# A change to a kernel

A Trainium2 kernel in raw Bass. Each change is traced through the code before it is run; then its result is given, and at the end why.

## The inputs

From the reference program:

~~~python
D_MODEL = 1024
BATCH = 1
SEQ = 1024
DEPTH = 1
DEC_BATCH = 1
DEC_SEQ = 32
PAST_LEN = 512
CHUNK = 64
HEAD_DIM = 64
FOX_HEADS = 8
SWA_HEADS = 8
SWA_KV_HEADS = 2
SWA_GROUP = SWA_HEADS // SWA_KV_HEADS
WINDOW = 128
WIN_CHUNKS = WINDOW // CHUNK
NUM_BUCKETS = 32
MAX_DISTANCE = 128
D_FF = 2816
CONV_W = 3
Q_BLOCK = 128
RMS_EPS = 1e-6
FORGET_BIAS_INIT = 3.0
FOX_W = FOX_HEADS * HEAD_DIM
SWA_W = SWA_HEADS * HEAD_DIM
SWA_KV_W = SWA_KV_HEADS * HEAD_DIM
IN_W = 3 * FOX_W + FOX_HEADS + SWA_W + 2 * SWA_KV_W + 2 * D_MODEL
SCALE = HEAD_DIM ** -0.5
kernel_name = 'hybrid_fox_swa_convffn_stream'
_drawn_inputs = setup_inputs
def setup_inputs(seed: int = 0) -> dict:
    key = jax.random.key(seed)
    ks = jax.random.split(key, 24)
    def nrm(k, shape, scale):
        return jax.random.normal(k, shape, jnp.float32) * scale
    return {
        'x_prompt': nrm(ks[0], (BATCH, SEQ, D_MODEL), 1.0),
        'x_sample': nrm(ks[1], (DEC_BATCH, DEC_SEQ, D_MODEL), 1.0),
        'cache_fox_k': nrm(ks[2], (DEPTH, DEC_BATCH, PAST_LEN, FOX_HEADS, HEAD_DIM), 1.0),
        'cache_fox_v': nrm(ks[3], (DEPTH, DEC_BATCH, PAST_LEN, FOX_HEADS, HEAD_DIM), 1.0),
        'cache_fox_logf': jax.nn.log_sigmoid(FORGET_BIAS_INIT + nrm(ks[4], (DEPTH, DEC_BATCH, PAST_LEN, FOX_HEADS), 1.0)),
        'cache_swa_k': nrm(ks[5], (DEPTH, DEC_BATCH, WINDOW, SWA_KV_HEADS, HEAD_DIM), 1.0),
        'cache_swa_v': nrm(ks[6], (DEPTH, DEC_BATCH, WINDOW, SWA_KV_HEADS, HEAD_DIM), 1.0),
        'state_ffn_conv': nrm(ks[7], (DEPTH, DEC_BATCH, CONV_W - 1, D_FF), 1.0),
        'rel_bias': nrm(ks[8], (NUM_BUCKETS, SWA_HEADS), 0.5),
        'norm_mix_pre': 1.0 + nrm(ks[9], (DEPTH, D_MODEL), 0.05),
        'norm_mix_post': 1.0 + nrm(ks[10], (DEPTH, D_MODEL), 0.05),
        'norm_ffn_pre': 1.0 + nrm(ks[11], (DEPTH, D_MODEL), 0.05),
        'norm_ffn_post': 1.0 + nrm(ks[12], (DEPTH, D_MODEL), 0.05),
        'w_in': nrm(ks[13], (DEPTH, D_MODEL, IN_W), D_MODEL ** -0.5),
        'fox_f_bias': FORGET_BIAS_INIT + nrm(ks[14], (DEPTH, FOX_HEADS), 0.5),
        'swa_sinks': nrm(ks[15], (DEPTH, SWA_HEADS), 0.5),
        'w_proj_fox': nrm(ks[16], (DEPTH, FOX_W, D_MODEL), FOX_W ** -0.5),
        'w_proj_swa': nrm(ks[17], (DEPTH, SWA_W, D_MODEL), SWA_W ** -0.5),
        'w_o': nrm(ks[18], (DEPTH, D_MODEL, D_MODEL), D_MODEL ** -0.5),
        'w_up': nrm(ks[19], (DEPTH, D_MODEL, 2 * D_FF), D_MODEL ** -0.5),
        'conv_w': nrm(ks[20], (DEPTH, CONV_W, D_FF), CONV_W ** -0.5),
        'conv_b': nrm(ks[21], (DEPTH, D_FF), 0.02),
        'w_down': nrm(ks[22], (DEPTH, D_FF, D_MODEL), D_FF ** -0.5),
    }
def setup_inputs(seed=0):
    import zlib
    import numpy as np
    out = dict(_drawn_inputs(seed))
    spreads = {}
    factors = {'swa_sinks': 8.0, 'conv_b': 4.812}
    for name, (base, spread) in spreads.items():
        noise = np.random.default_rng([zlib.crc32(name.encode()), seed]).standard_normal(out[name].shape)
        drawn = base * np.exp(spread * noise) if base else spread * noise
        out[name] = jnp.asarray(drawn.astype(out[name].dtype))
    for name, factor in factors.items():
        out[name] = (out[name] * factor).astype(out[name].dtype)
    return out
~~~

## The kernel

This version passes the check below. Parts that the changes do not touch are left out, as marked.

~~~python
import numpy as np
import concourse.bass as bass
from concourse import mybir
F32 = mybir.dt.float32
F32R = mybir.dt.float32r
ALU = mybir.AluOpType
ACT = mybir.ActivationFunctionType
AX = mybir.AxisListType
P = 128
D = 1024
KT = D // P
SEQ, DEC, PAST, WIN = 1024, 32, 512, 128
TOK = SEQ + DEC
NT = SEQ // P
HD = 64
HEADS = 8
PAIRS = HEADS // 2
# ... lines 18 to 21 left out
SCALE = HD ** -0.5
CH = TOK // 3
# ... lines 24 to 33 left out
SLABS = [("f", 0)]
for pair in range(PAIRS):
    if pair == 0:
        SLABS += [("fk", 0), ("fv", 0), ("fq", 0)]
    gate = 2 * pair + (pair > 0)
# ... lines 39 to 49 left out
SLAB = {name: n for n, name in enumerate(SLABS)}
# ... lines 51 to 56 left out
NRAW, NSPL = 2, 3
HB = TOK // 2
CB = HB // 2
# ... lines 60 to 62 left out
GAP = 2
# ... lines 64 to 66 left out
NOP, NRA, NRB, NIN = 4, 5, 6, 10
# ... lines 68 to 99 left out
def program(nc, x_prompt, x_sample, cache_fox_k, cache_fox_v, cache_fox_logf, cache_swa_k, cache_swa_v,
# ... lines 101 to 110 left out
    at = [(nc.sbuf_base + 63) // 64 * 64]
# ... lines 112 to 123 left out
    qs, _ = place("qs", [P, 2 * PAIRS, DEC])
# ... lines 125 to 127 left out
    raw, _ = place("raw", [P, NRAW, KT, P])
    ring_h, _ = place("ring_h", [P, NSPL, KT, P], F32R)
    ring_l, _ = place("ring_l", [P, NSPL, KT, P], F32R)
# ... lines 131 to 138 left out
    ktn, o2 = place("ktn", [P, TOK], offset=o_oth)
    vqn, o2 = place("vqn", [P, TOK], offset=o2 + 4 * TOK)
# ... lines 141 to 146 left out
    qsw, o_qf = place("qsw", [P, 4, SEQ], F32R)
# ... lines 148 to 202 left out
    wo = [place(f"wo{k}", [P, 2, D], F32R, offset=R1 + 8 * D * k)[0] for k in range(KT - 1)]
# ... lines 204 to 288 left out
    assert o2 + 4 * BLOCK <= o_t1f
# ... lines 290 to 298 left out
    bank = [nc.alloc_psum_tensor(f"bank{i}", [P, 512], F32) for i in range(8)]
    ident = cst[:, 0:P]
    sem = nc.alloc_semaphore
# ... lines 302 to 304 left out
    raw_in = [sem(f"raw_in{i}") for i in range(NRAW)]
    slab_split = sem("slab_split")
    x_in = [sem(f"x_in{i}") for i in range(NT + 1)]
    chunk_full = sem("chunk_full")
    freed_dve = sem("freed_dve")
# ... lines 310 to 326 left out
    hi_done = sem("hi_done")
    q_ready = sem("q_ready")
# ... lines 329 to 348 left out
    smp_cum = sem("smp_cum")
    gm_in = [sem("gm_in0"), sem("gm_in1")]
    gm2_in = [sem(f"gm2_in{i}") for i in range(4)]
    sig_done = sem("sig_done")
    m_ready = sem("m_ready")
    mf_out = [sem("mf_out0"), sem("mf_out1")]
# ... lines 355 to 360 stand in the diff
    mix_sq = sem("mix_sq")
    mix_free = sem("mix_free")
    x1_ready = sem("x1_ready")
    x1_out = [sem("x1_out0"), sem("x1_out1")]
    xt_in = [sem("xt_in0"), sem("xt_in1")]
    g_in = [sem("g_in0"), sem("g_in1")]
# ... lines 367 to 412 left out
    class Order:
        def __init__(self, eng, s):
            self.eng, self.s, self.v = eng, s, 0
        def link(self, ins):
            ins.then_inc(self.s, 1)
            self.v = self.v + 1
            self.eng.wait_ge(self.s, self.v)
        def mark(self, ins):
            ins.then_inc(self.s, 1)
# ... lines 422 to 428 left out
    def product_done(f, name, c):
        return len(PLAIN_ORDER) * PLAIN + 14 * (f - PLAIN) + 2 * PRODUCTS.index(name) + c + 1
# ... lines 431 to 488 left out
    def slab_chunks(n):
        return {"wf": 6, "ws": 6, "wo": 0}.get(SLABS[n][0], 3)
    first_chunk = [0]
    for n in range(S_FFN):
        first_chunk.append(first_chunk[-1] + slab_chunks(n))
    early = [(0, 0), (1, 0), (2, 0), (0, 1), (0, 2), (1, 1), (1, 2), (2, 1), (2, 2)]
    def position(n, c):
        return early.index((n, c)) if n < 3 else first_chunk[n] + c
    def slab_end(n):
        return max(position(n, c) for c in range(3)) + 1 if n < 3 else first_chunk[n + 1]
    owner = []
    for n in range(S_FFN):
        owner += ["act" if SLABS[n][0] == "gate" else "dve"] * slab_chunks(n)
    CHUNKS = len(owner)
    reads = {w: [sum(o == w for o in owner[:i]) for i in range(CHUNKS + 1)] for w in ("act", "dve")}
    freed = {"act": freed_act, "dve": freed_dve}
# ... lines 505 to 511 left out
    def fillers(p, s):
        if p == 0:
            i = s + 1
        elif p == 1:
            i = s - 1
        elif s in (-1, 3) or s > NU + 2:
# ... lines 518 to 523 left out
    SW_STEPS = 2 * NT + 4
    SW_CHUNKS = [(n, c) for n in range(SLAB["sq", 2], SLAB["gate", 15] + 1) for c in range(3)]
    SW_COUNT = [2 if s == NT else 1 for s in range(SW_STEPS)]
    assert sum(SW_COUNT) == len(SW_CHUNKS)
    def sw_fillers(s):
        i = sum(SW_COUNT[:s])
        return SW_CHUNKS[i:i + SW_COUNT[s]] if s >= 0 else []
# ... lines 531 to 546 left out
                at_unit.append(ti0)
                ti0 += len(halves(*UNITS[(s - 1) % NU][1:]))
    T_SMP = ti0
    row_turns = {i + k for pair_rows in at_row.values() for i in pair_rows for k in range(3)}
    T_SWA = T_SMP + 8 + 4
    SW_T = [(0 if qb else 1) for qb in range(NT)]
# ... lines 553 to 559 stand in the diff
    T_KW = SW_TI[KW_STEP - 1] - 1
    T_MIX = SW_TI[-1]
    S_FOX = PAIRS * PIECES
    S_SMP = S_FOX
    S_SW = S_SMP + 4
    U_SMP = PAIRS * NU
# ... lines 566 to 579 left out
    def cols(w, c, width=P):
        return w[:, :, c:c + width]
    def slab_source(n):
        name, i = SLABS[n]
        if name in ("wf", "ws"):
            w = w_proj_fox if name == "wf" else w_proj_swa
            return w[0].rearrange("(k p) c -> p k c", p=P)[:, :, 2 * P * i:2 * P * i + 2 * P]
        if name == "wo":
            return w_o[0][P * i:P * i + P, :]
        starts = dict(f=C_FF, fq=C_FQ, fk=C_FK, fv=C_FV, sq=C_SQ, sk=C_SK, sv=C_SV, gate=C_GA)
        if name == "gate" and i >= KT:
            return cols(win, C_GB + P * (i - KT))
        return cols(win, starts[name] + P * i)
    def raw_slot(n, like):
        r = raw[:, n % NRAW]
# ... lines 595 to 598 left out
    def kind(n):
        return "proj" if slab_chunks(n) == 6 else ("row" if SLABS[n][0] == "wo" else "col")
# ... lines 601 to 610 left out
    FW, FLOW = 64, 32
# ... lines 612 to 618 left out
    with nc.Block() as block:
        def flat(slot):
            return slot.rearrange("p k c -> p (k c)")
        @block.sync
        def _(sp):
            def load(n, count_expr, dst, src):
                sp.wait_ge(slab_split, count_expr)
                sp.dma_start(dst, src).then_inc(raw_in[n % NRAW], 16)
            def slab_load(n):
                wait(sp, slab_split, n - NRAW + 1)
                dst, src = raw_slot(n, kind(n)), slab_source(n)
                if n == S_F:
                    dst, src = dst[:, :, 0:FW], src[:, :, 0:FW]
                sp.dma_start(dst, src).then_inc(raw_in[n % NRAW], 16)
# ... lines 633 to 650 left out
            with nc.allow_non_contiguous_dma(reason="a few numbers"):
                for dst, src in loads:
                    sp.dma_start(dst, src).then_inc(setup_in, 16)
# ... lines 654 to 656 left out
            def up_load(f, j):
                n = S_FFN + 2 * f + j
                if f == 0:
                    sp.wait_ge(slab_split, n - NRAW + 1)
                elif f - 1 < PLAIN:
                    sp.wait_ge(slab_split, n - NRAW + 1)
                else:
                    sp.wait_ge(w_ready, blocks_made(f - 1, ("P2", "P4")[j]))
                sp.dma_start(raw[:, n % NRAW], cols(wup, j * FF + f * P)).then_inc(raw_in[n % NRAW], 16)
# ... lines 666 to 668 left out
            def down_load(name, x, k):
# ... lines 670 to 684 left out
                if name == "P1":
                    wait_room(sp, "raw_u" if k == 0 else "raw_v" if k == 1 else "P1" if k < 6 else "P6" if k < 10 else "P2")
                    dst = (a11 if x == "A" else w1)[k]
                elif x == "A21":
                    wait_room(sp, "P5" if k < 8 else "P3")
                    dst = a21[k]
                elif x == "A22":
                    wait_room(sp, "P4" if k < 8 else "P3")
                    dst = a22[k]
                elif x == "A":
                    j = HK * RING_A.index(name) + k
                    dst = ra[j % NRA]
# ... lines 697 to 701 left out
                else:
                    j = HK * RING_B.index(name) + k
                    dst = rb[j % NRB]
# ... lines 705 to 712 left out
                sp.dma_start(dst[:, :], src).then_inc(k_in[i % NIN], 16)
# ... lines 714 to 765 left out
        def weight_block(f, name):
            n = S_FFN + 2 * f
            ru, rv = flat(raw[:, n % NRAW]), flat(raw[:, (n + 1) % NRAW])
# ... lines 769 to 771 left out
        def slot(name):
# ... lines 773 to 775 left out
            return tuple(w[:, i // 2, 4 * (i % 2):4 * (i % 2) + 4, :] for w in (ring_h, ring_l))
        @block.gpsimd
        def _(pool):
            order = Order(pool, pool_seq)
            order.link(nc.gpsimd.memset(zero, 0.0))
            order.link(nc.gpsimd.memset(power, -0.5))
            def split(src, high, low):
                order.link(nc.gpsimd.tensor_tensor(high, src, zero.to_broadcast(list(src.shape)), ALU.add))
# ... lines 784 to 789 stand in the diff
                nc.gpsimd.tensor_tensor(stat[0:r, inv:inv + 1], stat[0:r, inv:inv + 1], power[0:r, :], ALU.pow
                                        ).then_inc(scale_ready, 1)
            def mix_scales(t):
                pool.wait_ge(mix_mean, t + 1)
                row_scale(rows(t), 5, 2)
                pool.wait_ge(mix_sq, 3 * t + 3)
                row_scale(rows(t), 12, 8)
            def pre_scales(tiles):
                for t in tiles:
                    pool.wait_ge(pre_sq, t + 1)
# ... lines 800 to 808 stand in the diff
                        high, src = ring_h[:, n, :, 0:FLOW], raw[:, n, :, 0:FLOW]
                        order.link(nc.gpsimd.tensor_tensor(high, src, zero.rearrange("p (k c) -> p k c", c=1)
                                                           .to_broadcast([P, KT, FLOW]), ALU.add))
                        nc.gpsimd.tensor_tensor(ring_h[:, n, :, FLOW:FLOW + HEADS], src[:, :, 0:HEADS],
                                                high[:, :, 0:HEADS].bitcast(F32), ALU.subtract).then_inc(slab_split, 1)
                    else:
# ... lines 815 to 817 left out
                else:
                    pool.wait_ge(wo_high, k + 1)
                    if k == KT - 1:
                        for e in range(2):
                            pool.wait_ge(m_sum, 3 * KT - 3 + e)
                            cols_e = slice(512 * e, 512 * e + 512)
                            nc.gpsimd.tensor_tensor(wo_last_l[e][:, :], flat(raw[:, n % NRAW])[:, cols_e],
                                                    wo_last_h[:, cols_e].bitcast(F32), ALU.subtract
                                                    ).then_inc(slab_split if e else wo_half, 1)
                        continue
                    nc.gpsimd.tensor_tensor(wo[k][:, 1, :], flat(raw[:, n % NRAW]), wo[k][:, 0, :].bitcast(F32),
                                            ALU.subtract).then_inc(slab_split, 1)
            for t in range(NT + 1):
                mix_scales(t)
                if t % 2 and t // 2 < 2:
                    n = S_FFN + t // 2
                    pool.wait_ge(raw_in[n % NRAW], 16 * (n // NRAW + 1))
                    pool.wait_ge(chunk_full, CHUNKS)
                    ring_split(n)
            def plain_slabs(f):
                for j in range(2):
                    n = S_FFN + 2 * f + j
                    pool.wait_ge(raw_in[n % NRAW], 16 * (n // NRAW + 1))
                    if n - NSPL >= S_FFN:
                        g, i = divmod(n - NSPL - S_FFN, 2)
                        pool.wait_ge(up_full, plain_done(g, (6, 7)[i]))
                    else:
                        pool.wait_ge(chunk_full, CHUNKS)
                    ring_split(n)
            def weight_sums(f):
                n = S_FFN + 2 * f
                for i in range(2):
                    pool.wait_ge(raw_in[(n + i) % NRAW], 16 * ((n + i) // NRAW + 1))
                ru, rv = flat(raw[:, n % NRAW]), flat(raw[:, (n + 1) % NRAW])
                order.link(nc.gpsimd.tensor_tensor(sw4[:, 0, :], rv[:, 0:512], rv[:, 512:1024], ALU.add))
                order.link(nc.gpsimd.tensor_tensor(sw4[:, 1, :], sw4[:, 0, :], ru[:, 0:512], ALU.subtract))
# ... lines 854 to 903 left out
        def _(pe):
# ... lines 905 to 912 left out
            def dense_chunk(n, c, k_tiles=KT, xh=ht_h, xl=ht_l, col=0, q=None):
                q = position(n, c) if q is None else q
                pe.wait_ge(slab_split, n + 1)
# ... lines 916 to 923 left out
                mm.then_inc(chunk_full, 1)
# ... lines 925 to 933 left out
            def dense_half(n, c, i):
                q = position(n, c)
                if i == 0:
                    pe.wait_ge(slab_split, n + 1)
# ... lines 938 to 942 left out
                if i:
                    mm.then_inc(chunk_full, 1)
            def forget_dense(c):
                q = position(S_F, c)
                pe.wait_ge(slab_split, S_F + 1)
# ... lines 948 to 954 left out
                mm.then_inc(chunk_full, 1)
# ... lines 956 to 1031 left out
            pe.wait_ge(freed_dve, reads["dve"][slab_end(SLAB["fk", 0])])
# ... lines 1033 to 1035 left out
            for p in range(PAIRS):
                for s in range(NU + 4 if p == LAST else NU):
# ... lines 1038 to 1046 left out
                    if p == 0 and s == 0:
                        pe.wait_ge(freed_dve, reads["dve"][slab_end(SLAB["fv", 0])])
                        row_tiles(vqn)
                    if s == K_ROWS[p]:
                        pe.wait_ge(freed_dve, reads["dve"][first_chunk[VALUES[p + 1]]])
                        row_tiles(ktn)
                    if s == V_ROWS[p]:
                        pe.wait_ge(freed_dve, reads["dve"][first_chunk[QUERIES[p + 1]]])
# ... lines 1055 to 1148 left out
            for s in range(SW_STEPS):
                if s == SMP_J:
                    sample_scores()
                elif s < len(SWU):
                    if s in Q_FIRST:
                        pe.wait_ge(q_ready, Q_FIRST[s])
# ... lines 1155 to 1169 left out
            for i in range(3 * KT):
# ... lines 1171 to 1174 left out
                pe.wait_ge(slab_split, n + 1)
                if i == 1:
                    pe.wait_ge(freed_act, reads["act"][first_chunk[S_WS]])
                    pe.wait_ge(freed_dve, reads["dve"][first_chunk[S_WS]])
# ... lines 1179 to 1183 left out
                mm.then_inc(chunk_full, 1)
# ... lines 1185 to 1190 left out
            for t in range(NT + 1):
                r = rows(t)
                pe.wait_ge(m_ready, M_FOX + 3 * (KT - 1) + min(2, (P * t + r - 1) // CH) + 1)
                if t == 1:
                    pe.wait_ge(m_ready, M_FOX + 3 * KT)
                for e in range(2):
                    wait(pe, mix_free, 2 * t + e - 5)
                    cols_e = slice(512 * e, 512 * e + 512)
                    for k in range(KT):
# ... lines 1200 to 1202 left out
                        elif t == 0 and (e == 0 or last):
                            pe.wait_ge(slab_split, SLAB["wo", k] + 1)
# ... lines 1205 to 1211 left out
            def plain_products(f):
                for i, (kind_, t, c) in enumerate(PLAIN_ORDER):
# ... lines 1214 to 1227 left out
                    pe.wait_ge(slab_split, n + 1)
# ... lines 1229 to 1358 left out
        def _(act):
            order = Order(act, act_seq)
            cp = ACT.Copy
            def copy(out, in_, scale=1.0):
                return nc.scalar.activation(out, in_, cp, scale=scale)
            act.dma_start(gbc[:, :], norm_mix_pre.to_broadcast([P, D])).then_inc(gbc_in, 16)
            act.dma_start(cst[:, :], consts).then_inc(ident_in, 16)
            def highs(i, outs):
                act.wait_ge(t_full, i + 1)
                for k, (o, b) in enumerate(outs(tbank(i))):
                    ins = copy(o, b)
                    if k == len(outs(tbank(i))) - 1:
                        ins.then_inc(t_high, 1)
# ... lines 1372 to 1376 left out
            def forget_lows(c):
                q = position(S_F, c)
                act.wait_ge(chunk_full, q + 1)
                copy(ls1[:, CH * c:CH * c + CH], bank[q % 3][FLOW:FLOW + HEADS, 0:CH]).then_inc(forget_low, 1)
# ... lines 1381 to 1399 left out
            def fold_low(v, w):
                act.wait_ge(pv_full, v + 1)
                wait(act, pv_free, v)
                copy(otmp[0:HD, 0:w], bank[7][HD:P, 0:w]).then_inc(pv_low, 1)
            def gate_store(i, c):
                j = 3 * i + c
                q = first_chunk[SLAB["gate", i]] + c
                act.wait_ge(chunk_full, q + 1)
                wait(act, gate_out[j % 2], 16 * (j // 2))
                copy(gst[:, j % 2, :], bank[q % 3][:, 0:CH]).then_inc(freed_act, 1)
                act.wait_ge(freed_act, reads["act"][q + 1])
                act.dma_start(d_gate[i][:, CH * c:CH * c + CH], gst[:, j % 2, :]).then_inc(gate_out[j % 2], 16)
            def query_highs(n, c, q_out, h0, sample):
                t0, w, d = split_tokens(c)
                q = first_chunk[n] + c
                act.wait_ge(chunk_full, q + 1)
# ... lines 1416 to 1419 left out
                copy(q_out[HD:P, h0 + 1, t0:t0 + w], b[HD:P, 0:w], SCALE).then_inc(hi_done, 1)
# ... lines 1421 to 1441 left out
            def head_keys(p, h, half):
                act.wait_ge(freed_dve, reads["dve"][slab_end(KEYS[p])])
                wait(act, s_full, (p - 1) * PIECES + BEFORE[HEAD_U * (h + 1)])
                ins = copy(kh[HD * half:HD * half + HD, h, :], ktn[HD * h:HD * h + HD, 0:SEQ])
                if half:
                    ins.then_inc(khi, 1)
            def head_queries(p, h):
                act.wait_ge(freed_dve, reads["dve"][first_chunk[QUERIES[p]] + 3])
# ... lines 1450 to 1453 left out
                copy(qf[HD * h:HD * h + HD, h, :], q[HD * h:HD * h + HD, 0:SEQ], SCALE).then_inc(qhi, 1)
            def head_values(p, h):
                act.wait_ge(kv_rows, 2 * p + 2)
                wait(act, pv_full, (p - 1) * V_PAIR + V_PAIR // 2 * (h + 1))
                copy(vhl[:, :, h, 0:HD], rowsn[:, 0:NT, HD * h:HD * h + HD]).then_inc(vhi, 1)
            def out_high(i):
                act.wait_ge(pv_free, V_PAIR * (i + 1))
                copy(ot_h[:, i, 0:SEQ], ot32[:, i, 0:SEQ]).then_inc(ot_high, 1)
            def sw_out_high(i):
                act.wait_ge(pv_free, V_SW + (NT if i < 2 else len(SWU)))
                copy(ot_h[:, i, 0:SEQ], ot32[:, i, 0:SEQ]).then_inc(ot_high, 1)
# ... lines 1465 to 1569 left out
            for c in range(3):
                query_highs(SLAB["sq", 1], c, qsw, 2, qs[:, PAIRS + 1, :])
# ... lines 1572 to 1582 left out
            for s in range(2):
                act.wait_ge(mf_out[s], 64)
            for dst, cache, new in ((kwn, cache_swa_k, sk_s), (vwn, cache_swa_v, sv_s)):
                act.dma_start(dst[:, 0, :], cache[0, 0].rearrange("t h d -> t (h d)")).then_inc(smp_in, 16)
                act.dma_start(dst[0:DEC, 1, :], new[0, 0, WIN - DEC:].rearrange("t h d -> t (h d)")).then_inc(smp_in, 16)
            for h in range(4):
# ... lines 1589 to 1605 stand in the diff
                    for k in range(sw_turns(j)):
                        highs(SW_TI[j] + k, lambda b: [(ptw_h[:, k, :], b[:, :])])
                if s >= 3 and SWU[s - 3]:
                    fold_low(V_SW + s - 3, 512)
                if s == SMP_J:
                    act.wait_ge(mx_ready, U_SW + SMP_J + 1)
# ... lines 1612 to 1615 left out
                elif s < len(SWU):
# ... lines 1617 to 1621 left out
                        x = p4[:, qb % 2, h, 0:w]
                        nc.scalar.activation(x, x, ACT.Exp, bias=att[:, 8 + a + h:9 + a + h],
                                             accum_out=att[:, 24 + a + h:25 + a + h])
                    nc.scalar.activation(att[:, 32 + a:36 + a], att[:, 16 + a:20 + a], ACT.Exp).then_inc(exp_done, 1)
                if s in SW_QUERIES:
                    sw_query_highs(*SW_QUERIES[s])
# ... lines 1628 to 1633 stand in the diff
                if s == NT + 5:
                    sw_out_high(1)
            for i in (2, 3):
                sw_out_high(i)
            for n, c in sw_fillers(SW_STEPS - 1):
                gate_store(SLABS[n][1], c)
            def gate_load2(i):
                j, c = divmod(i, 3)
                sl = slice(CH * c, CH * c + CH)
# ... lines 1643 to 1645 left out
            def merge_high(i):
                j, c = divmod(i, 3)
                act.wait_ge(m_sum, i + 1)
                copy(m_h[:, j, CH * c:CH * c + CH], merge_bank(i)[:, 0:CH]).then_inc(mh_done, 1)
            W_HIGHS = [1, 3, 5, 9, 12, 15, 18, 21]
            def out_weight_high(k):
                n = SLAB["wo", k]
                act.wait_ge(raw_in[n % NRAW], 16 * (n // NRAW + 1))
                high = wo_last_h[:, :] if k == KT - 1 else wo[k][:, 0, :]
                copy(high, flat(raw[:, n % NRAW])).then_inc(wo_high, 1)
            for s in range(2):
                act.wait_ge(gate_out[s], 16 * (23 - s))
            act.wait_ge(chunk_full, first_chunk[S_WS])
# ... lines 1659 to 1661 left out
            for i in range(3 * KT):
# ... lines 1663 to 1671 left out
                if i in W_HIGHS:
                    out_weight_high(W_HIGHS.index(i))
            merge_high(3 * KT - 1)
            act.wait_ge(chunk_full, CHUNKS)
# ... lines 1676 to 1705 left out
            def plain_evict(f, i):
# ... lines 1707 to 1715 left out
                for o, x, w in pieces(t, c):
                    dst = uext[:, f % 2, GAP + o:GAP + o + w] if kind_ == "u" else uv[f % 2][:, o:o + w]
                    ins = copy(dst, bank[b][:, x:x + w])
                ins.then_inc(up_act, 1)
            def weight_high(f, name):
                if name == "P1":
                    n = S_FFN + 2 * f
                    act.wait_ge(raw_in[n % NRAW], 16 * (n // NRAW + 1))
                if name == "P6":
                    act.wait_ge(sums_made, f - PLAIN + 1)
                if name == "P4":
                    n = S_FFN + 2 * f + 1
                    act.wait_ge(raw_in[n % NRAW], 16 * (n // NRAW + 1))
# ... lines 1729 to 1736 left out
                copy(h, x).then_inc(w_high, 1)
            def token_high(i):
                act.wait_ge(t_sum[i], 1)
                if i == 1:
                    act.wait_ge(up_full, plain_done(PLAIN - 1, 7))
                    copy(m_h[:, 0:4, HB:TOK], t1f[:, :, :]).then_inc(t_hi[i], 1)
                else:
                    g = {2: 0, 3: 1, 0: 2}[i]
                    copy(tb[g][0][:, :, :], tb[g][2][:, :, :]).then_inc(t_hi[i], 1)
            def p1_out(f, c):
# ... lines 1747 to 1749 left out
                copy(p1s[:, CB * c:CB * c + CB], bank[c][:, 0:CB]).then_inc(up_act, 1)
            def c11_out(f, c):
# ... lines 1752 to 1754 left out
                copy(uext[:, f % 2, GAP + CB * c:GAP + CB * c + CB], bank[c][:, 0:CB]).then_inc(up_act, 1)
            def operand_highs(s):
# ... lines 1757 to 1768 left out
                copy(o[0][:, :], raw_a(name, k)[:, :]).then_inc(a_high, 1)
# ... lines 1770 to 1773 left out
                copy(o[2][:, :], raw_b(name, k)[:, :]).then_inc(b_high, 1)
            def sample_high(i):
                act.wait_ge(ysr_in, 16 * (i + 1))
                act.wait_ge(up_full, product_done(FT - 1, "P7", 1))
                copy(ysm[:, HK * i:HK * i + HK, 0:DEC], ysr[i][:, :, :]).then_inc(ysm_high, 1)
            def move_out(name, dst):
                for t in range(4):
                    wait_tile(act, name, t)
                    copy(dst[t][:, :], bank[PRODUCT_BANKS[name][t]][:, :]).then_inc(act_moved, 1)
            def move_sample(name, dst):
                wait_tile(act, name, 3)
                copy(dst[0:2 * DEC, :], bank[SAMPLE[name][0]][0:2 * DEC, :]).then_inc(act_moved, 1)
# ... lines 1786 to 1846 left out
            for s in range(4, N_STEPS):
# ... lines 1848 to 1860 left out
                if name == "P4" and k == 3:
                    act.wait_ge(sum_a, sum_a_made("P7", HK - 1))
                    copy(jks[0][0:DEC, :], h0[DEC:2 * DEC, :]).then_inc(fin_fold, 1)
# ... lines 1864 to 1875 left out
            copy(jks[1][0:DEC, :], z1[DEC:2 * DEC, :]).then_inc(fin_fold, 1)
# ... lines 1877 to 1882 left out
        def _(dve):
            order = Order(dve, dve_seq)
# ... lines 1885 to 1899 left out
            def copy_chunk(dst, q, c):
                dve.wait_ge(chunk_full, q + 1)
                V.tensor_copy(dst[:, CH * c:CH * c + CH], bank[q % 3][:, 0:CH]).then_inc(freed_dve, 1)
            def forget_chunk(c):
# ... lines 1904 to 1906 left out
                V.scalar_tensor_tensor(ls0[:, CH * c:CH * c + CH], bank[q % 3][0:HEADS, 0:CH], smallf[0:HEADS, 0:1],
                                       ls1[:, CH * c:CH * c + CH], ALU.add, ALU.add).then_inc(freed_dve, 1)
            def early_chunk(dst, n, c):
                copy_chunk(dst, position(n, c), c)
            for t in range(NT + 1):
# ... lines 1912 to 1916 left out
                V.scalar_tensor_tensor(hn[0:r, t % 2, :], xin[0:r, t, :], stat[0:r, 27 + t:28 + t], gbc[0:r, :],
                                       ALU.mult, ALU.mult).then_inc(h_rows, 1)
# ... lines 1919 to 1929 left out
            dve.wait_ge(freed_dve, position(S_F, 2) + 1)
            V.scalar_tensor_tensor(lsr[:, 0, :], ls0[:, :], -1.0, ls0[:, :], ALU.mult, ALU.max).then_inc(misc_dve, 1)
# ... lines 1932 to 1956 left out
            V.tensor_tensor_scan(cum[:, SEQ + PAST:], ones[:, 0:DEC], lsr[:, 0, SEQ:TOK],
                                 cum[:, SEQ + PAST - 1:SEQ + PAST], ALU.mult, ALU.subtract).then_inc(misc_dve, 1)
            hi = [0]
            def query_lows(n, c, q_out, h0):
                t0, w, _ = split_tokens(c)
                hi[0] += 1
                dve.wait_ge(hi_done, hi[0])
# ... lines 1964 to 1966 left out
                V.scalar_tensor_tensor(q_out[0:HD, h0 + 1, t0:t0 + w], b[HD:P, 0:w], SCALE,
                                       q_out[HD:P, h0 + 1, t0:t0 + w].bitcast(F32), ALU.mult, ALU.subtract
                                       ).then_inc(freed_dve, 1)
# ... lines 1970 to 1989 left out
            def head_query_lows(p, h):
                f = 2 * p + h
                dve.wait_ge(qhi, f + 1)
                hi_rows, lo_rows = slice(HD * h, HD * h + HD), slice(HD * (1 - h), HD * (1 - h) + HD)
                q = vqn if p else qn0
                V.scalar_tensor_tensor(qf[lo_rows, h, :], q[hi_rows, 0:SEQ], SCALE, qf[hi_rows, h, :].bitcast(F32),
                                       ALU.mult, ALU.subtract).then_inc(kq_ready, 1)
# ... lines 1997 to 2106 left out
            for g in range(2):
# ... lines 2108 to 2116 left out
                V.tensor_scalar(att[:, 2 + g:3 + g], att[:, 0:1], -1.0, None, ALU.mult).then_inc(mx_ready, 1)
            for i in range(PAIRS):
                out_low(i)
            for g in range(2):
# ... lines 2121 to 2123 left out
                V.tensor_scalar(pss[:, g, :], pss[:, g, :], att[:, 6:7], None, ALU.mult).then_inc(p_ready, 1)
# ... lines 2125 to 2132 left out
                for h in range(2):
                    for e in range(2):
                        c = 2 * DEC * e + DEC * h
                        ins = V.tensor_copy(o3[HD * h:HD * h + HD, 2 * g + e, :], pv[HD * h:HD * h + HD, e, c:c + DEC])
                ins.then_inc(pv_free, 1)
# ... lines 2138 to 2141 left out
            for c in range(3):
                query_lows(SLAB["sq", 1], c, qsw, 2)
            dve.wait_ge(freed_dve, reads["dve"][slab_end(SLAB["sq", 1])])
            V.tensor_copy(att[0:1, 60:61], att_one).then_inc(q_ready, 1)
            for j in range(KT):
# ... lines 2147 to 2149 left out
                for c in range(3):
                    q = first_chunk[S_WF] + 3 * j + c
                    dve.wait_ge(chunk_full, q + 1)
                    V.tensor_tensor(mst[:, j % 2, CH * c:CH * c + CH], bank[q % 3][:, 0:CH],
                                    gm[:, j % 2, CH * c:CH * c + CH], ALU.mult).then_inc(freed_dve, 1)
                dve.wait_ge(freed_dve, reads["dve"][first_chunk[S_WF] + 3 * j + 3])
# ... lines 2156 to 2158 left out
            def sw_maxima(j):
# ... lines 2160 to 2164 left out
                for h in range(4):
# ... lines 2166 to 2168 left out
                    ins = V.tensor_tensor_reduce(
# ... lines 2170 to 2172 left out
                    if h % 2 == 1:
                        ins.then_inc(s_free, 1)
                dve.wait_ge(s_free, S_SW + 2 * j + 2)
                link(V.tensor_tensor(att[:, 44:48], att[:, 44:48], smallf[:, 8 + 4 * g:12 + 4 * g], ALU.max))
                link(V.tensor_scalar(att[:, 8 + a:12 + a], att[:, 44:48], -1.0, None, ALU.mult))
                V.tensor_tensor(att[:, 16 + a:20 + a], smallf[:, 8 + 4 * g:12 + 4 * g], att[:, 44:48],
                                ALU.subtract).then_inc(mx_ready, 1)
            def sw_normalise(j):
# ... lines 2181 to 2187 left out
                for h in range(4):
                    ins = V.tensor_scalar(p4[:, qb % 2, h, 0:w], p4[:, qb % 2, h, 0:w], att[:, 40 + h:41 + h],
                                          None, ALU.mult)
                ins.then_inc(p_ready, 1)
            def sw_sums(j):
                g, qb = SWU[j]
                v = V_SW + j
                dve.wait_ge(pv_low, v_low(v))
                pv = bank[7][0:HD, :].rearrange("p (i e c) -> p i e c", i=2, e=2)
                ot = otmp[0:HD, :].rearrange("p (i e c) -> p i e c", i=2, e=2)
                dst = slice(P * qb, P * qb + P)
# ... lines 2199 to 2214 stand in the diff
                dve.wait_ge(hi_done, hi[0])
                for g in range(2):
                    for h in range(4):
                        a = HD * (h % 2)
                        ins = V.tensor_copy(qg[HD * g:HD * g + HD, DEC * h:DEC * h + DEC],
                                            qs[a:a + HD, PAIRS + 2 * g + h // 2, :])
                ins.then_inc(misc_dve, 1)
            def sample_maxima():
# ... lines 2223 to 2232 left out
                link(V.tensor_scalar(att[:, 2:4], att[:, 0:2], -1.0, None, ALU.mult))
                V.tensor_tensor(att[:, 6:8], smallf[:, 16:18], att[:, 0:2], ALU.subtract).then_inc(mx_ready, 1)
            def sample_normalise():
# ... lines 2236 to 2239 left out
                for g in range(2):
                    ins = V.tensor_scalar(psw[:, g, :], psw[:, g, :], att[:, 50 + g:51 + g], None, ALU.mult)
                ins.then_inc(p_ready, 1)
# ... lines 2243 to 2248 left out
            def sample_outputs():
                dve.wait_ge(pv_full, V_SW + SMP_J + 1)
                o3 = o32[:, 0:PAIRS * DEC].rearrange("p (i c) -> p i c", i=PAIRS)
                for g in range(2):
                    for h in range(4):
                        a = HD * (h % 2)
                        ins = V.tensor_copy(o3[a:a + HD, 2 * g + h // 2, :],
                                            bank[7][HD * g:HD * g + HD, P * g + DEC * h:P * g + DEC * h + DEC])
                ins.then_inc(pv_free, 1)
# ... lines 2258 to 2263 left out
            for s in range(SW_STEPS):
# ... lines 2265 to 2268 left out
                elif s < len(SWU):
# ... lines 2270 to 2272 left out
                elif 2 <= s < len(SWU) + 2:
                    for k in range(sw_turns(s - 2)):
                        lows(SW_TI[s - 2] + k, lambda b: (ptw_l[:, k, :], b[:, :], ptw_h[:, k, :]))
                if s - 1 == SMP_J:
                    sample_normalise()
                elif 1 <= s <= len(SWU):
                    sw_normalise(s - 1)
                if s - 3 == SMP_J:
# ... lines 2281 to 2291 stand in the diff
                    out_low(PAIRS + 1)
            for i in (2, 3):
                out_low(PAIRS + i)
            V.tensor_copy(att[0:1, 60:61], att_one).then_inc(ot_done, 1)
            def merge_low(i):
                j, c = divmod(i, 3)
                sl = slice(CH * c, CH * c + CH)
                dve.wait_ge(mh_done, i + 1)
                V.tensor_tensor(m_l[:, j, sl], merge_bank(i)[:, 0:CH], m_h[:, j, sl].bitcast(F32), ALU.subtract
                                ).then_inc(m_ready, 1)
            for i in range(3 * KT):
                j, c = divmod(i, 3)
                q = first_chunk[S_WS] + i
                sl = slice(CH * c, CH * c + CH)
                dve.wait_ge(sig_done, KT + i + 1)
                dve.wait_ge(chunk_full, q + 1)
                b = merge_bank(i)[:, 0:CH]
                V.tensor_tensor(b, b, gate2[i % 4][:, :], ALU.mult).then_inc(freed_dve, 1)
                if i >= 1:
                    merge_low(i - 1)
                dve.wait_ge(freed_dve, reads["dve"][q + 1])
                V.tensor_tensor(b, b, fox2[i % 4][:, :], ALU.add).then_inc(m_sum, 1)
            merge_low(3 * KT - 1)
            def mix_low(t):
                r = rows(t)
                for e in range(2):
                    k, c = slice(4 * e, 4 * e + 4), slice(P * t, P * t + r)
# ... lines 2319 to 2322 left out
            for t in range(NT + 1):
# ... lines 2324 to 2328 left out
                for e in range(2):
                    V.scalar_tensor_tensor(x1[0:r, t % 2, 512 * e:512 * e + 512], mix_bank(t, e)[0:r, :],
                                           stat[0:r, 5:6], g_post[0:r, 512 * e:512 * e + 512], ALU.mult, ALU.mult
# ... lines 2332 to 2340 left out
                V.scalar_tensor_tensor(h2n[0:r, :], x1[0:r, t % 2, :], stat[0:r, 12:13], g_ffn[0:r, :],
                                       ALU.mult, ALU.mult).then_inc(h_rows, 1)
# ... lines 2343 to 2351 left out
            def conv_taps(f, taps):
                x, o = uext[:, f % 2], conv[f % 2]
                W2 = TOK + GAP
                if 0 in taps:
# ... lines 2356 to 2360 left out
                    link(V.tensor_scalar(o[:, :], x[:, 0:W2], cwt[:, 0, f:f + 1], cwt[:, 3, f:f + 1], ALU.mult, ALU.add))
# ... lines 2362 to 2368 left out
            def gated(f):
# ... lines 2370 to 2372 left out
                V.tensor_tensor(conv[f % 2][:, :], conv[f % 2][:, :], uv[f % 2][:, :], ALU.mult).then_inc(y_done, 1)
# ... lines 2374 to 2410 left out
            def out_sum(f, what, c):
# ... lines 2412 to 2416 left out
                for o, i, w in pieces(t, c):
                    dst = uext[:, f % 2, GAP + o:GAP + o + w] if what == "c12" else uv[f % 2][:, o:o + w]
                    ins = V.tensor_tensor(dst, bank[b + c][:, i:i + w], x[:, CB * c + i:CB * c + i + w], ALU.add)
                ins.then_inc(up_dve, 1)
            def operand_sums(s):
# ... lines 2422 to 2437 left out
                if name == "P7":
# ... lines 2439 to 2442 left out
                    V.tensor_tensor(raw_b("P7", k)[:, :], raw_b("P7", k)[:, :],
                                    ra[(HK * RING_A.index("P7") + k) % NRA][:, :], ALU.subtract).then_inc(sum_b, 1)
# ... lines 2445 to 2567 left out
            for t in (2, 3):
                dve.wait_ge(scale_ready, 3 * (NT + 1) + FINAL.index(t) + 1)
# ... lines 2570 to 2573 left out
def constants():
# ... lines 2575 to 2580 left out
    half, exact = 16, 8
# ... lines 2582 to 2610 left out
~~~

## The check

Each version is built for the chip and then run in the instruction-level simulator with its race detector on. The run must end, and the outputs must be finite and agree with the reference within bounds. A version can fail by a data race, a semaphore race, a deadlock, NaN or inf, wrong values, a read of memory that it has not written, or a refusal by the build. The simulator fills memory that was never written with NaN and refuses most reads of bytes that still belong to an earlier tile. The race detector takes semaphore waits and drains, with what follows from them, as order. Queue order serves between TensorE's matmuls and transposes, except in the row-tile case below; on another engine it does not order a compute instruction's write after an earlier compute instruction's read, whatever the distance. It also counts as data races, when nothing orders them, two engines on one PSUM bank and 32-partition quadrant, reads included; two matmuls from different row tiles of one tiling mode into one bank and quadrant; and two Pool instructions in which different Q7 cores both read or both write the same 16 partitions, the cores being counted from each operand's start partition. A wait on an engine's compute instruction covers its earlier compute instructions. Most reads of SBUF or PSUM bytes last written under another tensor's name are refused, padding included.

## Change 1, to the kernel above

~~~diff
--- before.py
+++ after.py
@@ -355,6 +355,7 @@
     m_sum = sem("m_sum")
     mh_done = sem("mh_done")
     wo_high = sem("wo_high")
+    sw_slab_high = sem("sw_slab_high")
     wo_half = sem("wo_half")
     bias_in = sem("bias_in")
     mixed = sem("mixed")
@@ -553,7 +554,13 @@
     SWU = [(0, qb) for qb in range(NT)] + [None] + [(1, qb) for qb in range(NT)]
     SMP_J, KW_STEP = NT, NT - 2
     SW_QUERIES = {NT - 1: (0, 0), NT: (0, 1), NT + 1: (1, 0), NT + 2: (1, 1)}
+    SW_SLABS = [SLAB["gate", 12], SLAB["gate", 13], SLAB["gate", 14], SLAB["gate", 15], SLAB["ws", 0], SLAB["ws", 1]]
+    SW_QUERY_LOWS = {SLAB["gate", 14]: ((0, 0), (0, 1)), SLAB["gate", 15]: ((1, 0), (1, 1))}
+    HI_SAMPLE = 4
     Q_FIRST = {0: 1, SMP_J + 1: 3, SMP_J + 1 + NT // 2: 5}
+    def sw_high_step(n):
+        return next(s + 1 for s in range(SW_STEPS) if sw_fillers(s)
+                    and max(first_chunk[m] + c + 1 for m, c in sw_fillers(s)) >= slab_end(n - NSPL))
     def sw_turns(j):
         return 2 - SW_T[SWU[j][1]] if SWU[j] else 2
     SW_TI = [T_SWA + sum(sw_turns(i) for i in range(j)) + (j >= KW_STEP - 1) for j in range(len(SWU) + 1)]
@@ -784,6 +791,14 @@
                 nc.gpsimd.tensor_tensor(low, src, high.bitcast(F32), ALU.subtract).then_inc(slab_split, 1)
             def ring_split(n):
                 split(flat(raw[:, n % NRAW]), flat(ring_h[:, n % NSPL]), flat(ring_l[:, n % NSPL]))
+            def sw_query_lows(half, i):
+                cols = slice(SEQ // 2 * half, SEQ // 2 * half + SEQ // 2)
+                for h in range(2):
+                    pool.wait_ge(hi_done, HI_SAMPLE + 4 * half + 2 * i + h + 1)
+                    hi_rows, lo_rows = slice(HD * h, HD * h + HD), slice(HD * (1 - h), HD * (1 - h) + HD)
+                    ins = nc.gpsimd.tensor_tensor(qsw[lo_rows, 2 * i + h, cols], (ktn, vqn)[i][hi_rows, cols],
+                                                  qsw[hi_rows, 2 * i + h, cols].bitcast(F32), ALU.subtract)
+                ins.then_inc(q_ready, 1)
             def row_scale(r, inv, mean_square):
                 order.link(nc.gpsimd.tensor_scalar(stat[0:r, inv:inv + 1], stat[0:r, mean_square:mean_square + 1],
                                                    EPS, None, ALU.add))
@@ -800,9 +815,16 @@
                     row_scale(rows(t), 27 + t, t)
             pre_scales(range(0, 3))
             for n in range(S_FFN):
+                for half, i in SW_QUERY_LOWS.get(n, ()):
+                    sw_query_lows(half, i)
                 pool.wait_ge(raw_in[n % NRAW], 16 * (n // NRAW + 1))
                 name, k = SLABS[n]
-                if name != "wo":
+                if n in SW_SLABS:
+                    pool.wait_ge(chunk_full, slab_end(n - NSPL))
+                    pool.wait_ge(sw_slab_high, SW_SLABS.index(n) + 1)
+                    nc.gpsimd.tensor_tensor(flat(ring_l[:, n % NSPL]), flat(raw[:, n % NRAW]),
+                                            flat(ring_h[:, n % NSPL]).bitcast(F32), ALU.subtract).then_inc(slab_split, 1)
+                elif name != "wo":
                     if n >= NSPL:
                         pool.wait_ge(chunk_full, slab_end(S_WS if SLABS[n] == ("ws", 3) else n - NSPL))
                     if n == S_F:
@@ -1589,17 +1611,21 @@
                 act.dma_start(bsw[DEC * h:DEC * h + DEC, :, :],
                               bass.AP(tensor=d_rel.tensor, offset=h * P * RELS + P - 1,
                                       ap=[[RELS - 1, DEC], [4 * P * RELS, 2], [1, WKEYS]])).then_inc(smp_in, 16)
+            def sw_weight_high(n):
+                act.wait_ge(raw_in[n % NRAW], 16 * (n // NRAW + 1))
+                act.wait_ge(chunk_full, slab_end(n - NSPL))
+                copy(flat(ring_h[:, n % NSPL]), flat(raw[:, n % NRAW])).then_inc(sw_slab_high, 1)
             def sw_query_highs(half, i):
                 cols = slice(SEQ // 2 * half, SEQ // 2 * half + SEQ // 2)
                 act.wait_ge(s_full, S_SW + NT * (half + 1))
                 for h in range(2):
-                    copy(qsw[HD * h:HD * h + HD, 2 * i + h, cols], (ktn, vqn)[i][HD * h:HD * h + HD, cols], SCALE
+                    copy(qsw[HD * h:HD * h + HD, 2 * i + h, cols], (ktn, vqn)[i][HD * h:HD * h + HD, cols]
                          ).then_inc(hi_done, 1)
             for s in range(SW_STEPS):
                 if s == NT - 1:
                     act.wait_ge(freed_dve, reads["dve"][slab_end(SLAB["sq", 3])])
-                    copy(qs[:, PAIRS + 2, :], ktn[:, SEQ:TOK], SCALE)
-                    copy(qs[:, PAIRS + 3, :], vqn[:, SEQ:TOK], SCALE).then_inc(hi_done, 1)
+                    copy(qs[:, PAIRS + 2, :], ktn[:, SEQ:TOK])
+                    copy(qs[:, PAIRS + 3, :], vqn[:, SEQ:TOK]).then_inc(hi_done, 1)
                 if 2 <= s < len(SWU) + 2 and SWU[s - 2]:
                     j = s - 2
                     act.wait_ge(pv_full, V_SW + j)
@@ -1628,6 +1654,9 @@
                 for n, c in sw_fillers(s - 1):
                     if SLABS[n][0] == "gate":
                         gate_store(SLABS[n][1], c)
+                for n in SW_SLABS:
+                    if s == sw_high_step(n):
+                        sw_weight_high(n)
                 if s == NT + 4:
                     act.wait_ge(q_ready, 5)
                     sw_out_high(0)
@@ -2199,16 +2228,12 @@
                 V.tensor_tensor(ot32[0:HD, 2 * g:2 * g + 2, dst], pv[:, :, 0, :], ot[:, :, 0, :], ALU.add)
                 V.tensor_tensor(ot32[HD:P, 2 * g:2 * g + 2, dst], pv[:, :, 1, :], ot[:, :, 1, :], ALU.add
                                 ).then_inc(pv_free, 1)
-            def sw_query_lows(half, i):
-                cols = slice(SEQ // 2 * half, SEQ // 2 * half + SEQ // 2)
-                for h in range(2):
-                    hi[0] += 1
-                    dve.wait_ge(hi_done, hi[0])
-                    hi_rows, lo_rows = slice(HD * h, HD * h + HD), slice(HD * (1 - h), HD * (1 - h) + HD)
-                    ins = V.scalar_tensor_tensor(qsw[lo_rows, 2 * i + h, cols], (ktn, vqn)[i][hi_rows, cols], SCALE,
-                                                 qsw[hi_rows, 2 * i + h, cols].bitcast(F32), ALU.mult, ALU.subtract)
-                ins.then_inc(q_ready, 1)
+            def scaled_chunk(dst, q, c):
+                dve.wait_ge(chunk_full, q + 1)
+                V.tensor_scalar(dst[:, CH * c:CH * c + CH], bank[q % 3][:, 0:CH], SCALE, None, ALU.mult
+                                ).then_inc(freed_dve, 1)
             def sample_queries():
+                assert hi[0] == HI_SAMPLE - 1
                 dve.wait_ge(t_full, T_KW + 1)
                 V.tensor_copy(kwt[:, :], tbank(T_KW)[:, 0:WKEYS]).then_inc(t_free, 1)
                 hi[0] += 1
@@ -2281,11 +2306,9 @@
                     sample_outputs()
                 elif s >= 3:
                     sw_sums(s - 3)
-                if s in SW_QUERIES:
-                    sw_query_lows(*SW_QUERIES[s])
                 for n, c in sw_fillers(s - 1):
                     if SLABS[n][0] == "sq":
-                        copy_chunk(ktn if SLABS[n][1] == 2 else vqn, first_chunk[n] + c, c)
+                        scaled_chunk(ktn if SLABS[n][1] == 2 else vqn, first_chunk[n] + c, c)
                 if s == NT + 5:
                     out_low(PAIRS)
                 if s == NT + 6:
~~~

### Trace

1. Hunks in order.
- a. New semaphore `sw_slab_high`.
- b. New constants `SW_SLABS` (gates 12 to 15, ws 0, ws 1), `SW_QUERY_LOWS`, `HI_SAMPLE = 4` and the helper `sw_high_step`.
- c. `sw_query_lows` is added on Pool. It reads `ktn`/`vqn` and `qsw`, writes `qsw`, waits on `hi_done` and increments `q_ready`.
- d. The Pool slab loop calls it before gates 14 and 15. For `SW_SLABS`, Pool writes only `ring_l` after `sw_slab_high`.
- e. ACT gains `sw_weight_high`, which writes `ring_h` from `raw`. `SCALE` leaves the ACT query copies.
- f. ACT calls `sw_weight_high` at step `sw_high_step(n)`.
- g. The DVE `sw_query_lows` is removed; `scaled_chunk` and an assert on `hi[0]` are added.
- h. The DVE step loop uses `scaled_chunk` for sq 2 and sq 3.

2. Filler numbering. `SW_STEPS` = 20 and `sum(SW_COUNT)` = 21, so there are 7 slabs of 3 chunks from sq 2 to gate 15. With B = `SLAB["sq", 2]`, gate 15 is B+6. The slab list is left out. `SW_SLABS` fits sq2, sq3, gate 11, 12, 13, 14, 15, then ws0 = B+7 and ws1 = B+8. Steps 0 to 7 take chunks 0 to 7, step 8 takes chunks 8 and 9, and step s > 8 takes chunk s+1.

3. `sw_high_step`, with ends counted from B's first chunk.
- gate 12 needs end 3 (B+0 is n−3), reached at s=2, so step 3.
- gate 13: end 6, step 6.
- gate 14: end 9, step 9.
- gate 15: end 12 means chunk 11 at s=10, so step 11.
- ws0: end 15, step 14.
- ws1: end 18, step 17.
All lie below 20, so `next` finds a value and `sw_slab_high` counts 1 to 6 in list order.

4. Ring ordering. ACT waits `raw_in` and `chunk_full >= slab_end(n - NSPL)` before overwriting `ring_h[:, n % 3]`. Pool waits the same two plus `sw_slab_high`, then increments `slab_split`. PE's `pe.wait_ge(slab_split, n + 1)` therefore follows both halves. The reload of `raw[:, n % 2]` waits `slab_split >= n - NRAW + 1`, which follows ACT's read through `sw_slab_high`. All operands are SBUF and start at partition 0, so every Q7 core keeps its own partitions. The ring is closed by those waits.

5. Deadlock? gate 14 covers chunks 15 to 17, first used by PE at step 14. Before it Pool needs `hi_done` up to 4+0+2+1+1 = 8, given at ACT step 8. PE step 9 waits `q_ready >= 3`. Pool reaches these calls after the gate 13 split, which needs ACT step 6 only. For gate 15, Pool needs `hi_done` 9 to 12, given at ACT steps 9 and 10, and the gate 14 split from ACT step 9. PE step 13 waits `q_ready >= 5`, and gate 15 is first used at step 17. ACT step 9 waits `s_full >= S_SW + 16`, the pieces of PE steps 0 to 7. Chunk 9 (gate 12, PE step 8) needs ACT step 3. The `raw` loads chain only on earlier splits. No cycle forms in the printed lines.

6. Counts on `hi_done`. The assert says three increments are counted before the sample copy, which is the fourth. The printed `query_lows(SLAB["sq", 1], c, qsw, 2)` loop alone gives 3; any other call is left out. The query copies give 5 to 12, and Pool's formula yields 5, 6, 7, 8, 9, 10, 11, 12. All increments come from ACT in order, so each value names one instruction.

7. Counts on `q_ready`. Value 1 comes from DVE before the loop; 2 to 5 now come from Pool. Could Pool's increment meet the wait for 1? It follows ACT step 7, which waits `s_full`, which follows PE step 0's `q_ready >= 1`. The order is forced, and no semaphore race arises.

8. Scaling. `ktn`/`vqn` now hold SCALE × q, and SCALE = 0.125 is exact. High is the f32r copy, low is the scaled value minus high, the same values as before. ACT's reads follow `freed_dve >= reads["dve"][slab_end(SLAB["sq", 3])]` at step 7. Pool's reads follow through `hi_done`. The overwrite of `qsw` follows PE's old reads through `s_full`. Values are unchanged.

9. Operand start partitions on Pool. For h=0, both inputs start at partition 0 and the output at 64. For h=1, inputs start at 64 and the output at 0. The two inputs agree with each other. The Trainium skill page "VectorE: DVE Perf Modes" lists a refusal for inputs with differing starts, which does not apply here. Whether a Pool output may start 64 partitions from its inputs, the Trainium skill does not say. A build refusal is possible but not shown.

10. Neighbours on Pool, first call `sw_query_lows(0, 0)`, columns 0:512.
- h=0 reads `ktn[0:64, 0:512]` and `qsw[0:64, 0]`, and writes `qsw[64:128, 0]`.
- h=1 reads `ktn[64:128]` and `qsw[64:128, 1]`, and writes `qsw[0:64, 1]`.
Counting cores from each operand's start, both instructions use cores 0 to 3. In h=0 core 0 reads partitions 0 to 15 and writes 64 to 79. In h=1 core 0 reads 64 to 79 and writes 0 to 15. Between these two, reads cover different partitions and writes cover different partitions, so the pair alone does not meet the rule.

11. The next pair, i=1. Its h=0 repeats the core mapping of the earlier h=0 on the same partitions, so the same cores touch them. No conflict among the four.

12. Against the slab splits. The instruction before the first call is the gate 13 low: 128 partitions from 0, so core 4 reads and writes partitions 64 to 79, then `.then_inc(slab_split, 1)`. Pool does not wait on it. The next Pool instruction, h=0, waits only `hi_done >= 5` and writes partitions 64 to 79 from core 0. Does `hi_done >= 5` imply the split finished? That increment follows ACT step 7, whose waits are `s_full` (PE step 7), `freed_dve` for sq 3, and chunks up to 6 or 7. gate 13's chunks start at 12 (PE step 11). Nothing in that chain passes `slab_split` for gate 13. Two unordered Pool instructions thus write the same 16 partitions from cores 4 and 0. The check counts this as a data race.

13. The trailing side may repeat it. The last h=1 reads partitions 64 to 127 with cores 0 to 3 and increments `q_ready`. The gate 14 low then reads those partitions with cores 4 to 7. Its waits are `raw_in`, `chunk_full >= end 9` (PE step 8, before the `q_ready >= 3` wait at step 9) and `sw_slab_high >= 3` (ACT step 9). ACT's step 9 waits before that point are partly left out and could reach PE step 9. The leading pair of step 12 has no such cover. The Trainium skill page "GPSIMD Engine Reference" states that consecutive Pool instructions are no barrier between Q7 cores.

14. Weighing. Deadlock, semaphore counts and values close in steps 5 to 8. A refusal of the shifted Pool output would come first but rests on no printed rule. The core conflict of step 12 follows from the missing wait on every schedule, met at the first `sw_query_lows` call before gate 14. The forecast is a data race on Pool.

Verdict before the run: it fails with a data race (chance of passing: 27 in 100).

### Result

The version failed with a data race.

~~~text
RaceCondition: Serialization hazard (Pool instruction with Q7 core 4 writing SBUF partitions 64-79 then Pool instruction with Q7 core 0 writing SBUF partitions 64-79): the earlier instruction is Pool instruction #97 and engine Pool is only synchronized with Pool instructions through #95 when the current instruction issues; two Q7 cores both reading, or both writing, the same 16 SBUF partitions at the same time can corrupt data and hang the Pool engine (seen on trn2 hardware). Make the Pool engine wait for the earlier instruction's completion before it issues the current one.
Earlier instruction:
I-1297 :  PL TensorTensor wait:S[sw_slab_high]>=2 out=[dt.float32r@ring_l_60_set:[[3072, 128], [1, 1024]]] in=[dt.float32@raw_58_set:[[2048, 128], [1, 1024]], dt.float32@ring_h_59_set:[[3072, 128], [1, 1024]]] op=AluOpType.subtract  update:S[slab_split]++1
Current instruction:
I-1299 :  PL TensorTensor wait:S[hi_done]>=5 out=[dt.float32r@qsw_73_set+262144:[[4096, 64], [1, 512]]] in=[dt.float32@ktn_66_set:[[1056, 64], [1, 512]], dt.float32@qsw_73_set:[[4096, 64], [1, 512]]] op=AluOpType.subtract 
~~~

## Trying a fix

Step 12 found this fault: I-1297 is gate 13's `ring_l` low, core 4 on partitions 64-79; I-1299 is the first query low, core 0 there, waiting only `hi_done` 5. Step 13's trailing side, at gate 15, needs a wait or an explicit drain too. Pool must wait on its own `slab_split` and `q_ready`.

~~~diff
--- before.py
+++ after.py
@@ -817,5 +817,7 @@
             for n in range(S_FFN):
                 for half, i in SW_QUERY_LOWS.get(n, ()):
+                    pool.wait_ge(slab_split, n)
                     sw_query_lows(half, i)
+                    pool.wait_ge(q_ready, 2 * half + i + 2)
                 pool.wait_ge(raw_in[n % NRAW], 16 * (n // NRAW + 1))
                 name, k = SLABS[n]
~~~

Slabs 0 to n-1 give one `slab_split` each, so count n finishes the preceding low. DVE gives `q_ready` 1 and the four calls give 2 to 5, so the second wait finishes each call before the next slab low. Both counts come from work already issued, apart from DVE's 1, which lies before the loop, so no cycle appears. The remaining risk is a second fault in left-out lines that this race hid. Chance of passing: 83 in 100.

The patched version passed the check.

The run confirms that the two waits cure the fault under the check; the patched version was not run on a chip. The `q_ready` wait was not tested alone. As it stands after every call, it also orders `i = 0` before `i = 1`, which step 11 finds unneeded, so that overlap is given up. The change itself is kept. No other printed place calls for a mend.

## Why change 1 failed

The check decides the case: two Pool instructions that nothing orders may not write the same 16 partitions from different Q7 cores, counted from each operand's start, even in different tensors. Before change 1 the query lows ran on DVE, which has no Q7 cores. The message says that this can corrupt data and hang Pool on trn2. The Trainium skill page "GPSIMD Engine Reference" confirms that consecutive Pool instructions are no barrier between cores.

The trace in hindsight. The forecast was right. Step 12 decided it, naming the reported pair and its two cores. Step 5's chunk counts hold: gate 15 has chunks 18 to 20 and step s takes chunk s+1, so its first use is step 17, and gate 14's chunks 15 to 17 start at step 14. Step 12 is false in "`s_full` (PE step 7)": for half 0 the wait is `S_SW + NT * (half + 1)` = `S_SW + 8`, which at two pieces a step, as step 5 counts them, is PE steps 0 to 3. Its conclusion stands, because gate 13's chunks start only at PE step 11. The run settles step 9's doubt: the build accepted the shifted Pool output. Step 2 guessed the left-out slab list; `sw_slab_high>=2` names gate 13 through the printed `SW_SLABS` and does not test that guess. Steps 6 and 13 rested in part on left-out lines. Step 13's possible trailing conflict was never reported by a run; the patched version puts the `q_ready` wait on that side.

To carry over. When an instruction moves onto Pool, count the Q7 cores from each operand's start and compare them with the Pool instructions before and after it. Where different cores both read or both write the same 16 partitions, look for an explicit Pool drain between the two, or a Pool wait that implies that the earlier instruction has completed, on its own semaphore or through other waits.
